# A change to a kernel

A Trainium2 kernel in Tile. Each change is traced through the code before it is run; then its result is given, and at the end why.

## The inputs

From the reference program:

~~~python
D_MODEL = 2048
BATCH = 1
SEQ = 512
DEPTH = 1
D_MIX = D_MODEL
HG_DK = 128
HG_DV = 128
HG_WIDTH = D_MIX // 2
HG_HEADS = HG_WIDTH // HG_DV
HG_QK = HG_HEADS * HG_DK
GDN_DK = 128
GDN_DV = 128
GDN_WIDTH = D_MIX - HG_WIDTH
GDN_HEADS = GDN_WIDTH // GDN_DV
GDN_QK = GDN_HEADS * GDN_DK
CONV_K = 4
CHUNK = 64
D_FF = 4 * D_MODEL
N_MOD = 6
EPS = 1e-6
HG_COLS = 2 * HG_QK + 2 * HG_WIDTH
GDN_CONV_CH = 2 * GDN_QK + GDN_WIDTH
GDN_COLS = GDN_CONV_CH + GDN_WIDTH + 2 * GDN_HEADS
IN_COLS = HG_COLS + GDN_COLS
kernel_name = "hybrid_hgrn2_gdn_parallel_heads_adaln"
_drawn_inputs = setup_inputs
def setup_inputs(seed: int = 0) -> dict:
    key = jax.random.key(seed)
    ks = jax.random.split(key, 20)
    f32 = jnp.float32
    nrm = lambda k, s, sc: jax.random.normal(k, s, f32) * sc
    gain = lambda k, s: 1.0 + 0.05 * jax.random.normal(k, s, f32)
    dtv = jnp.exp(jax.random.uniform(ks[13], (DEPTH, GDN_HEADS), f32, np.log(1e-3), np.log(1e-1)))
    return {
        "x": nrm(ks[0], (BATCH, SEQ, D_MODEL), 1.0),
        "c": nrm(ks[1], (BATCH, D_MODEL), 1.0),
        "w_ada": nrm(ks[2], (DEPTH, D_MODEL, N_MOD * D_MODEL), 0.5 * D_MODEL ** -0.5),
        "b_ada": nrm(ks[3], (DEPTH, N_MOD * D_MODEL), 0.02),
        "pre_mix_norm": gain(ks[4], (DEPTH, D_MODEL)),
        "post_mix_norm": gain(ks[5], (DEPTH, D_MODEL)),
        "pre_ffn_norm": gain(ks[6], (DEPTH, D_MODEL)),
        "post_ffn_norm": gain(ks[7], (DEPTH, D_MODEL)),
        "w_in": nrm(ks[8], (DEPTH, D_MODEL, IN_COLS), D_MODEL ** -0.5),
        "hg_lb_logits": nrm(ks[9], (DEPTH + 1, HG_HEADS, HG_DK), 0.5),
        "hg_norm": gain(ks[10], (DEPTH, HG_DV)),
        "gdn_conv_w": nrm(ks[11], (DEPTH, CONV_K, GDN_CONV_CH), CONV_K ** -0.5),
        "gdn_a_log": jnp.log(jax.random.uniform(ks[12], (DEPTH, GDN_HEADS), f32, 1.0, 16.0)),
        "gdn_dt_bias": dtv + jnp.log(-jnp.expm1(-dtv)),
        "gdn_norm": gain(ks[14], (DEPTH, GDN_DV)),
        "w_out": nrm(ks[15], (DEPTH, D_MIX, D_MODEL), D_MIX ** -0.5),
        "w_ff1": nrm(ks[16], (DEPTH, D_MODEL, D_FF), D_MODEL ** -0.5),
        "w_ff2": nrm(ks[17], (DEPTH, D_FF, D_MODEL), D_FF ** -0.5),
    }
def setup_inputs(seed=0):
    import zlib
    import numpy as np
    out = dict(_drawn_inputs(seed))
    spreads = {}
    factors = {'post_mix_norm': 3.543,
     'pre_ffn_norm': 3.63,
     'post_ffn_norm': 3.941,
     'hg_norm': 4.553,
     'gdn_norm': 5.726}
    for name, (base, spread) in spreads.items():
        noise = np.random.default_rng([zlib.crc32(name.encode()), seed]).standard_normal(out[name].shape)
        drawn = base * np.exp(spread * noise) if base else spread * noise
        out[name] = __import__('jax').numpy.asarray(drawn.astype(out[name].dtype))
    for name, factor in factors.items():
        out[name] = (out[name] * factor).astype(out[name].dtype)
    return out
~~~

## The kernel

This version passes the check below. Parts that the changes do not touch are left out, as marked.

~~~python
from contextlib import ExitStack
import concourse.bass as bass
import concourse.tile as tile
from concourse import mybir
from concourse._compat import with_exitstack
from concourse.masks import make_identity
F32 = mybir.dt.float32
F32R = mybir.dt.float32r
I16 = mybir.dt.int16
BF16 = mybir.dt.bfloat16
AF = mybir.ActivationFunctionType
ALU = mybir.AluOpType
P = 128
# ... lines 14 to 21 left out
NLAST = 5
# ... lines 23 to 31 left out
T = 512
D = 2048
KT = D // P
# ... lines 35 to 50 left out
GROUPS = [(0,), (1,)] + [(k, k + 1) for k in range(2, KT, 2)]
# ... lines 52 to 54 left out
def by_tiles(name, a):
    import numpy as np
    if name == "w_ada":
        w = a[0].reshape(P, KT, -1)
        out = []
        for g, j in SLOTS:
            n = len(GROUPS[g]) * P
            nr = 512 // n
            for seg in (1, 0):
                c0 = seg * D + GROUPS[g][0] * P
# ... lines 65 to 87 left out
def steps_of(key, n, k, quarter, ways):
    out = []
    for i in ORDER:
        for t in range(n):
            c, d, e = ((key, q, t) for q in ("11", "22", "12"))
            src = lambda j, q: quarter(q, t) if ways[j] == "dma" else (key, q, t)
            loads, raw, then = {
# ... lines 95 to 109 left out
def ff2_steps(jobs):
    out = []
    for s, (key, k, quarter) in enumerate(jobs):
        after = jobs[s + 1] if s + 1 < len(jobs) else None
        for i in ORDER3 if after is None else ORDER2:
            for t in range(2):
                c, d, e, f = ((key, q, t) for q in ("11", "22", "12", "n"))
                raw = {1: c, 2: (key, "21", t), 6: f, 5: c, 7: e, 3: d, 4: f}[i]
                loads = [(raw, quarter("21", t))] if i == 2 else []
                then = {1: [("dma", c, quarter("12", t))], 6: [("dma", f, quarter("21", t))]}.get(i, [])
                if after is not None and (i, t) in ((5, 1), (4, 0)):
                    l2, s2 = first_sums(after[0], 1 if i == 4 else 0, after[2])
                    loads, then = loads + l2, then + s2
                if s == 0 and (i, t) == (1, 0):
                    l2, s2 = first_sums(key, 1, quarter)
# ... lines 125 to 127 left out
class WeightStream:
    def __init__(self, nc, pool, plan, load_ahead, split_ahead, bufs):
        self.nc, self.pool, self.plan = nc, pool, plan
        self.la, self.sa, self.bufs = load_ahead, split_ahead, bufs
        self.on_get = None
        self.on_load = None
        self.alt = None
        self.pool_l = ()
        self.nl = self.ns = self.ng = 0
        self.raw, self.hl = {}, {}
# ... lines 138 to 150 left out
        self.slots = None
        self.spare = []
        self.pairs = [None]
    def _tag(self):
        key = self.loads[self.nl][0]
# ... lines 156 to 171 left out
    def _load(self):
        key, ap = self.loads[self.nl]
        e = self._tag()
        assert e is not None, key
        tag, pool, nb = e
        i = self.nt
        self.nt += 1
        self.held.setdefault(tag, []).append((key, i))
        if hasattr(pool, "tile"):
            raw = pool.tile([P, 1024], F32, tag=tag, name=f"raw{i}", bufs=nb)
        else:
            raw = pool
        self.nc.sync.dma_start(out=raw, in_=ap)
        self.raw[key] = raw
# ... lines 186 to 188 left out
    def _pair(self, i):
        kind = self.pairs.pop(0)
        self.pairs.append(kind)
        if kind is None:
            return (self.pool.tile([P, 1024], F32R, tag="wh", name=f"wh{i}", bufs=self.bufs[1]),
                    self.pool.tile([P, 1024], F32R, tag="wl", name=f"wl{i}", bufs=self.bufs[2]))
        if kind == "2":
            return (self.wide.tile([P, 1024], F32R, tag="wh2", name=f"wh{i}", bufs=1),
                    self.wide.tile([P, 1024], F32R, tag="wl2", name=f"wl{i}", bufs=1))
        w = self.wide.tile([P, 2048], F32R, tag=kind, name=f"w{i}", bufs=1)
        return w[:, :1024], w[:, 1024:]
    def _split(self):
        i = self.ns
        while self.nl < self.upto[i]:
            self._load()
        e = self.plan[i]
        step = e[1][0] == "step"
        key = e[3] if step else i
        raw = self.raw[key]
        self.uses[key] -= 1
        if not step and len(e) > 2:
            if isinstance(self.alt, list):
                h, lo = self.alt.pop(0)
            else:
                h, lo = (self.alt.tile([P, 1024], F32R, tag=t, name=f"{t}{i}", bufs=e[2]) for t in ("wh", "wl"))
        else:
# ... lines 215 to 221 stand in the diff
            lo.rearrange("p (k n) -> p k n", k=k),
        )
        self.ns += 1
        if step:
            for how, out, *src in e[4]:
                if out not in self.raw:
                    self.raw[out] = self.spare.pop(0)
                    self.spare.append(self.raw[out])
                o = self.raw[out]
                if how == "dma":
                    self.uses[out] -= 1
                    self.nc.gpsimd.dma_start(out=o, in_=src[0], accum_op=ALU.add)
                else:
                    for k_ in [out] + src:
                        self.uses[k_] -= 1
                    eng = self.nc.gpsimd if how == "pool" else self.nc.vector
                    eng.tensor_tensor(out=o, in0=self.raw[src[-1]], in1=self.raw[src[0]], op=ALU.add)
    def get(self, key):
        i = self.ng
        assert self.plan[i][0] == key, (self.plan[i][0], key)
        n = len(self.plan)
        st = min(n, i + 1 + (len(self.pairs) - 1 if len(self.pairs) > 1 else self.sa))
        if len(self.pairs) > 1:
            while self.ns < st:
                self._split()
            while self.nl < len(self.loads) and self._free():
                self._load()
        else:
            while self.nl < min(len(self.loads), self.upto[i] + self.la) and isinstance(self.loads[self.nl][0], int):
                self._load()
                while self.ns < min(self.nl, st):
                    self._split()
            while self.ns < st:
                self._split()
        self.ng += 1
        if self.on_get is not None:
            self.on_get()
        return self.hl.pop(i)
# ... lines 260 to 267 left out
):
    nc = tc.nc
    PSUM = bass.MemoryType.PSUM
    xf = x[0]
    outf = out[0]
    Wi = w_in[: KT * NH * P * 1024].rearrange("(i p n) -> i p n", p=P, n=1024)
    Wab = w_in[KT * NH * P * 1024 :].rearrange("(p n) -> p n", p=P)
    const = ctx.enter_context(tc.tile_pool(name="const", bufs=1))
    big = ctx.enter_context(tc.tile_pool(name="big", bufs=1))
    wpool = ctx.enter_context(tc.tile_pool(name="wpool", bufs=2))
    dram = ctx.enter_context(tc.tile_pool(name="dram", bufs=1, space=bass.MemoryType.DRAM))
    def wrow(W, r, nb):
        return W[r // 256 * 4 + nb], 2
    start_blocks, start_units = START_BLOCKS, START_UNITS
    NB_FF = DFF // P
    RB = 4
    NR = NB_FF // RB
    plan = []
    for i, (k0, nk, bls) in enumerate(start_units):
        plan.append((("in", i), (Wi[i], 8)))
    for i, col in enumerate(IN1_COLS):
# ... lines 289 to 294 stand in the diff
            for nb in nbs:
                e = (("out", r, nb), wrow(w_out, r * P, nb))
                other = (nb == 3 and i >= 8 - NLAST) or (nb == 0 and len(nbs) == 2 and i > 0)
                plan.append(e + (NLAST,) if other else e)
# ... lines 299 to 305 stand in the diff
        return lambda q, t: wrow(w_ff2, rs[t] * RB * P + (int(q[0]) - 1) * 256, m + 2 * (int(q[1]) - 1))[0]
    CHUNKS = [(0, NR - 1)] + [(r, r + 1) for r in range(1, NR - 1, 2)]
    for r in range(1, NR):
        plan += steps_of(("f1", r), 2, 8, f1_quarter(r), WAYS1)
    jobs = [(("s2", c_, m), 2, f2_quarter(rs, m)) for c_, rs in enumerate(CHUNKS) for m in range(2)]
    l2, s2 = first_sums(jobs[0][0], 0, jobs[0][2])
    e = plan[-2]
    plan[-2] = e[:2] + (e[2] + l2, e[3], e[4] + s2)
    plan += ff2_steps(jobs)
    psx = ctx.enter_context(tc.tile_pool(name="psx", bufs=1, space=PSUM))
    def bank(tag, name):
        return psx.tile([P, T], F32, tag=tag, name=name, bufs={"pj": PJ, "wg": 5 - PJ}.get(tag, 1))
    clock = [0.0]
    def mm(ps, lhsT, rhs, start=True, stop=True, cost=None, chain=False):
        nc.tensor.matmul(ps, lhsT=lhsT, rhs=rhs, start=start, stop=stop, skip_group_check=chain)
# ... lines 321 to 328 left out
    def tp(ps, in_):
        nc.tensor.transpose(out=ps, in_=in_, identity=ident)
        clock[0] += 0.107
    ws = WeightStream(nc, wpool, plan, 3, 1, (3, 2, 2, 3))
    ws.start()
    ident = const.tile([P, P], F32, name="ident")
    make_identity(nc, ident)
    ones = const.tile([P, P], F32, name="ones")
    nc.gpsimd.memset(ones, 1.0)
    onesr = const.tile([P, P], F32R, name="onesr")
    nc.gpsimd.tensor_copy(out=onesr, in_=ones)
# ... lines 340 to 381 left out
    hH = big.tile([P, KT, T], F32R, tag="hH", name="hH")
    hL = big.tile([P, KT, T], F32R, tag="hL", name="hL")
# ... lines 384 to 388 left out
    sc1f = const.tile([P, KT], F32, name="sc1f")
    shf = const.tile([P, KT], F32, name="shf")
# ... lines 391 to 431 left out
    def column_sum(ps, i, a, w, start=True, stop=True, cost=0.08, chain=False):
# ... lines 433 to 441 left out
    def mm3(ps, aH, aL, bH, bL, start, stop, chain=False):
        mm(ps, aH, bH, start, False, chain=chain)
        mm(ps, aH, bL, False, False, chain=chain)
        mm(ps, aL, bH, False, stop, chain=chain)
    partst = ExitStack()
    part_pool = partst.enter_context(tc.tile_pool(name="part", bufs=1))
# ... lines 448 to 453 left out
    def mt(tag, name, bufs=1, shape=(P, T), dt=F32):
# ... lines 455 to 460 left out
        nc.scalar.copy(out=up[:, 3:], in_=u)
# ... lines 462 to 513 left out
    sp = startst.enter_context(tc.tile_pool(name="start", bufs=1))
# ... lines 515 to 523 left out
    oT = big.tile([P, 16, T], F32, tag="y", name="xo")
# ... lines 525 to 546 left out
        nc.scalar.copy(out=convT, in_=pv[:, :96])
    pv = sm("pv")
    nc.tensor.transpose(out=pv[:, :114], in_=vec, identity=ident[:114, :114])
    nc.scalar.copy(out=vecT, in_=pv[:, :114])
# ... lines 551 to 571 left out
    junk = sp.tile([P, 1024], BF16, name="junkx")
    rstd = sp.tile([P, 4], F32, name="rstdx")
    stage = sp.tile([P, 4, T], F32, name="stage")
# ... lines 575 to 577 left out
    def x_thread():
        yield "xload", 0
        early[0] = bank("sg", "pt0")
        pr = bank("sh", "prx")
        def spread(tok, dg):
            ts = slice(tok * P, (tok + 1) * P)
            mm(pr[:, ts], ones, dg)
            nc.vector.tensor_copy(out=R1[:, ts], in_=pr[:, ts])
        for tok in range(4):
            for hf in range(2):
# ... lines 588 to 590 left out
                nc.scalar.activation(out=junk, in_=xn4[:, tok, hf * 1024 : (hf + 1) * 1024], func=AF.Square,
                                     accum_out=ssx2[:, hf, tok : tok + 1])
# ... lines 593 to 597 left out
            dg = sp.tile([P, P], F32, tag="dgx", bufs=2, name=f"dgx{tok}")
# ... lines 599 to 614 left out
            partial[bl] = part_pool.tile([P, T], F32, tag="part", bufs=6, name=f"part{nm}")
# ... lines 616 to 667 left out
        for kt in range(KT):
# ... lines 669 to 671 left out
        nc.scalar.copy(out=abT, in_=pab[:32, :])
# ... lines 673 to 793 left out
        for tok in range(4):
# ... lines 795 to 883 left out
    def halves(ps, lhsT, rhs, gs=(0, 1)):
# ... lines 885 to 893 left out
        ps = pj(f"pj{col}")
        for hf in range(2):
# ... lines 896 to 902 left out
        rs = mt("rs" + name[0], f"rs{name}", 1, (P, NCH))
# ... lines 904 to 925 left out
        junk = mt("junk", f"junk{h}", 1, (P, P), BF16)
# ... lines 927 to 932 left out
        kt = mt("kt", f"kt{h}", 2, (P, NCH, P))
# ... lines 934 to 947 left out
        rs = mt("ya", f"rsm{h}", 1, (P, NCH, P))
# ... lines 949 to 996 left out
    def gdn_rec(h):
# ... lines 998 to 1001 left out
        junk = mt("junkq", f"junkq{h}", 1, (P, P), BF16)
# ... lines 1003 to 1014 left out
        at = mt("at", f"at{h}", 1, (P, NCH, P))
# ... lines 1016 to 1037 left out
        for l, extra in ((4, values), (5, queries)):
            py = pw(f"py{h}_{l}")
            halves(py, lambda s, ch: Ap[s, ch, s], lambda s, ch: Ud[s, ch, :])
            Y = mt("ya", f"Y{h}_{l}", 1, (P, NCH, P))[:, :, :64]
# ... lines 1042 to 1057 left out
        nc.scalar.copy(out=U[:64, :, :64], in_=Ud[:64])
        nc.scalar.copy(out=U[64:, :, 64:], in_=Ud[64:])
        py = pw(f"py{h}_6")
        for ch in range(NCH):
            mm(py[:64, ch, :64], Ap[64:, ch, :64], Ud[64:, ch, :])
        Y = mt("ya", f"Y{h}_6", 1, (P, NCH, P))[:, :, :64]
# ... lines 1064 to 1070 left out
        kt, vb = d["kt"], d["vb"]
        sso = mt("sso", f"sso{h}", 1, (P, NCH))
        S = None
        for ch in range(NCH):
            cs = slice(ch * P, (ch + 1) * P)
            if ch == 0:
                R = vb[:, 0, :]
            else:
                p1 = pq(f"p1_{h}_{ch}")
                mm(p1, kT[:, cs], S)
                R = mt("R", f"R{h}_{ch}", 2, (P, P))
# ... lines 1082 to 1102 left out
            if ch < NCH - 1:
                S = Sn
# ... lines 1105 to 1117 left out
    def hg_rec(h):
        d = heads[("h", h)]
        f, KS, qs, QP, vT = (d[k] for k in ("f", "KS", "qs", "QP", "v"))
        at = mt("hat", f"hat{h}", 1, (P, NCH, P))
# ... lines 1122 to 1129 left out
        for l in range(7):
            b = 1 << l
            nb = T // (2 * b)
# ... lines 1133 to 1158 left out
        nc.scalar.copy(out=vk, in_=pv)
# ... lines 1160 to 1165 left out
        nc.scalar.copy(out=kk[:, : NCH - 1], in_=pk[:, : NCH - 1])
# ... lines 1167 to 1169 left out
        junk = mt("hjunk", f"hjunk{h}", 1, (P, P), BF16)
        S = None
        for ch in range(NCH):
            cs = slice(ch * P, (ch + 1) * P)
# ... lines 1174 to 1186 left out
            if ch < NCH - 1:
                S = Sn
# ... lines 1189 to 1198 left out
    gacc = []
    def ada_tile(name):
        return part_pool.tile([P, T], F32, tag="part", bufs=6, name=name)
# ... lines 1202 to 1206 left out
    def ada_rest():
# ... lines 1208 to 1211 left out
        def finish(seg, cb, acc):
# ... lines 1213 to 1218 left out
            dst, bias = (sc1f, b_scf) if seg == 4 else (shf, b_shf)
# ... lines 1220 to 1222 left out
            ks = slice(4 * cb, 4 * cb + 4)
# ... lines 1224 to 1245 left out
    def ada_gtf():
# ... lines 1247 to 1251 left out
            g = mids[0].tile([P, 2, T], F32R, tag="gs", bufs=1, name=f"gsplit{cb}")
# ... lines 1253 to 1260 left out
        for i in range(len(seq) + LOOK + 7):
# ... lines 1262 to 1264 left out
            if queue and i >= LOOK:
# ... lines 1266 to 1269 left out
                if r == KT - 1:
                    bgt = ada_tile(f"bgf{cb}")[0:1, :]
                    nc.sync.dma_start(out=bgt, in_=b_ada[:, 5 * D + cb * 512 : 5 * D + (cb + 1) * 512])
# ... lines 1273 to 1281 left out
    gsteps = ada_gtf()
    steps = ada_rest()
    pace = {"on": False, "n": 0, "done": 0}
    total = sum(1 for e in plan if e[0][0] == "in1") - 12
    def on_get():
# ... lines 1287 to 1289 left out
        while pace["done"] * total < pace["n"] * 198:
            pace["done"] += 1
            next(steps, None)
    ws.on_get = on_get
# ... lines 1294 to 1306 left out
            yield "started", 0
            yield 3.45
            yield from gdn_solve(h)
    def hg_thread():
        for h in range(NH):
            yield "hq", h
            yield "hpre", h
            yield 3.0
            yield from hg_rec(h)
            yield from hg_fin(h)
# ... lines 1317 to 1323 stand in the diff
            u = src0(*bl)
            if bl[1] == 0:
                (hpre if bl[0] == "h" else gpre)(bl[2], 0, u)
        for key, tok in (((*G0[2],), ("gpre", 0)), ((*G0[3],), ("gate_g", 0)), ((*H0[1],), ("started", 0)),
                         ((*H0[2],), ("hpre", 0)), ((*H0[3],), ("gate_h", 0))):
            if key in bls:
                tokens.add(tok)
    def fill_thread():
        for i, (k0, nk, bls) in enumerate(start_units):
            yield from start_unit(i)
            if k0 + nk < KT:
                continue
# ... lines 1336 to 1354 left out
        for i, (need, tok) in enumerate(((("hrec", 0), None), (("hrec", 0), None), (("hv", 0), ("hpre", 1)),
# ... lines 1356 to 1371 left out
        for _ in steps:
            pass
        ws.on_get = None
        for cb in range(4):
            cs = slice(cb * 512, (cb + 1) * 512)
            wp = ada_tile(f"wpost{cb}")
            nc.sync.dma_start(out=wp, in_=post_mix_norm[0, cs].partition_broadcast(P))
            ps = pj(f"pgw{cb}")
            mm(ps, ones, gacc[cb])
            nc.vector.tensor_tensor(out=gacc[cb], in0=ps, in1=wp, op=ALU.mult)
        def on_get():
            for _ in range(2):
                next(gsteps, None)
        ws.on_get = on_get
        ps3 = [pj(f"pout0_{tok}") for tok in range(3)]
# ... lines 1387 to 1395 stand in the diff
                out_mm(ps3[tok], w, r, tok, i == 0, i == 7)
                yield 0
        after.append(ps3)
    after = []
    oH = big.tile([P, 16, T], F32R, tag="hH", name="oH")
    oL = big.tile([P, 16, T], F32R, tag="hL", name="oL")
    ET = mybir.EngineType
    fill = [fill_thread(), None]
    clock[0] = dma[0] = X_IN
    ws.on_load = on_load
    with tc.manual_schedule(engines={ET.PE, ET.Activation, ET.SP}):
        run([ada_thread(), x_thread(), mod_thread()], fill, True, SLACK1)
    startst.close()
    pools["mix"] = mixst.enter_context(tc.tile_pool(name="mix", bufs=1))
    with tc.manual_schedule(engines={ET.PE, ET.SP}):
        run([gdn_thread(), hg_thread(), solve_thread()], fill, False, SLACK)
    mixst.close()
    mixAst.close()
    x2d = dram.tile([T, D], F32, name="x2d")
    gd = [dram.tile([7, P, 2, T], F32, name=f"gd{r}") for r in range(NR)]
    with ExitStack() as st:
# ... lines 1417 to 1453 stand in the diff
        for nb in range(1, 4):
            ps4 = [bank("pj", f"pout{nb}_{tok}") for tok in range(3)] + [bank("sg", f"pout{nb}_3")]
            n = 8 if nb < 3 else 8 - NLAST
            for i, r in enumerate(OUT_PAIRS[:n]):
                if nb == 1:
                    out_mm(ps03, ws.get(("out", r, 0)), r, 3, i == 0, i == 7)
                w = ws.get(("out", r, nb))
                for tok in range(4):
                    out_mm(ps4[tok], w, r, tok, i == 0, i == 7)
# ... lines 1463 to 1521 stand in the diff
        def ybank(name):
            return bank("wg", name)
        def zbank(name):
# ... lines 1525 to 1533 stand in the diff
            G = gslots(r)
            nc.vector.tensor_tensor(out=S[:, 0], in0=G[:, 3], in1=G[:, 0], op=ALU.subtract)
            nc.vector.scalar_tensor_tensor(out=S[:, 1], in0=S[:, 0], scalar=-1.0, in1=G[:, 1],
                                           op0=ALU.mult, op1=ALU.subtract)
            nc.vector.tensor_tensor(out=S[:, 2], in0=G[:, 1], in1=G[:, 0], op=ALU.subtract)
            nc.vector.scalar_tensor_tensor(out=S[:, 3], in0=S[:, 1], scalar=-1.0, in1=G[:, 2],
                                           op0=ALU.mult, op1=ALU.subtract)
        def split_to(src, H, L):
            nc.scalar.copy(out=H.bitcast(F32R), in_=src)
            nc.vector.tensor_tensor(out=L.bitcast(F32R), in0=src, in1=H.bitcast(F32), op=ALU.subtract)
        parts = {}
        def g_split(r, grp):
            G = gslots(r)
            if grp == 0:
                for u in range(2):
                    split_to(S[:, 2 * u : 2 * u + 2], Yv[:, 12 + 2 * u : 14 + 2 * u], S[:, 2 * u : 2 * u + 2])
                parts[(r, 0)] = [(0, 4, 0, Yv[:, 12:16]), (0, 4, 1, S)]
                return
            for u in (slice(0, 1), slice(1, 3)):
                split_to(G[:, 1:4][:, u], Yv[:, 12:15][:, u], G[:, 1:4][:, u])
            parts[(r, 1)] = [(4, 7, 0, Yv[:, 12:15]), (4, 7, 1, G[:, 1:4])]
        def g_last(i):
# ... lines 1556 to 1563 left out
            elif i == 4:
                nc.vector.tensor_tensor(out=S[:, 0], in0=G[:, 3], in1=G[:, 0], op=ALU.subtract)
                nc.vector.scalar_tensor_tensor(out=S[:, 1], in0=S[:, 0], scalar=-1.0, in1=G[:, 1],
                                               op0=ALU.mult, op1=ALU.subtract)
                to(6, S[:, 1])
                nc.vector.tensor_tensor(out=S[:, 2], in0=G[:, 1], in1=G[:, 0], op=ALU.subtract)
                to(5, S[:, 0])
                nc.vector.scalar_tensor_tensor(out=S[:, 3], in0=S[:, 1], scalar=-1.0, in1=G[:, 2],
                                               op0=ALU.mult, op1=ALU.subtract)
                to(7, S[:, 2])
                to(3, S[:, 3])
        def g_store(r, grp):
            for i0, i1, h, v in parts.pop((r, grp)):
                nc.sync.dma_start(out=gd[r][i0:i1, :, h, :].rearrange("s p n -> p s n"),
                                  in_=v.rearrange("p s j n -> p s (j n)"))
        A = {}
        def h_sums():
            bufs = {i: (xbuf(i, 0, f"h{i}H"), xbuf(i, 1, f"h{i}L")) for i in (5, 6, 7)}
            for i in bufs:
                A[i] = tuple(b.rearrange("p (k n) -> p k n", k=8) for b in bufs[i])
# ... lines 1584 to 1626 stand in the diff
                if j < 2:
                    for t in range(2):
                        nc.scalar.activation(out=G[:, 1 - t, j, :], in_=v[:, t, :], func=AF.Relu)
                else:
                    nc.scalar.activation(out=G[:, 2:4, j - 2, :], in_=v, func=AF.Relu)
            squared(G[:, 0:4])
            g_sums(0)
            g_split(0, 0)
        def ff1(r):
            G = gslots(r)
            xs = [xbank(f"px{r}_{u}") for u in range(2)]
            ys, es = [None] * 2, [stage(f"e{r}_{u}", (P, 4, 256)) for u in range(2)]
            for idx, i in enumerate(ORDER):
# ... lines 1640 to 1645 left out
                if r == NR - 1:
                    if idx == 4:
                        n2 = [fp.tile([P, 2048], F32, tag=t, bufs=1, name=f"n2{t}") for t in ("x51", "x61")]
                        ws.spare = [n[:, 1024 * u : 1024 * u + 1024] for n in n2 for u in range(2)]
                    for n in {1: (0,), 3: (1, 2), 4: (3,), 5: (4,), 6: (5, 6)}.get(idx, ()):
                        load_c(0, n)
                    if idx == 6:
                        g_last(7)
                        n3 = fp.tile([P, 2048], F32, tag="x71", bufs=1, name="n3")
                        ws.slots += [(f"x71{u}", n3[:, 1024 * u : 1024 * u + 1024], 1) for u in range(2)]
                        ws.pairs = ["x60", "x70"] + ws.pairs
                for u in range(2):
                    wH, wL = ws.get(("f1", r, i, u))
# ... lines 1659 to 1667 left out
                    for k in range(8):
                        mm3(ps, wH[:, k, :], wL[:, k, :], A[i][0][:, k, :], A[i][1][:, k, :],
# ... lines 1670 to 1718 left out
        def ff2s(c, m, end=False):
# ... lines 1720 to 1725 left out
            for idx, i in enumerate(ORDER3 if final else ORDER2):
# ... lines 1727 to 1730 left out
                if i in (1, 6, 7, 4):
                    pss_ = xs
                elif i == 2:
                    pss_ = [zbank(f"qz{c}_{m}_{tb}") for tb in range(2)]
                else:
                    if i == 5:
                        held["y"] = [ybank(f"qy{c}_{m}_{tb}") for tb in range(2)]
                    pss_ = held["y"]
                w, b = {}, cs_[(c, i)]
                last = (c, m, i) == (len(CHUNKS) - 1, 1, ORDER2[-1])
                for t, tb in ((0, 0), (1, 0), (0, 1), (1, 1)) if last else ((0, 0), (0, 1), (1, 0), (1, 1)):
# ... lines 1742 to 1744 left out
                    if True:
                        ts = slice(tb * P, (tb + 1) * P)
# ... lines 1747 to 1766 left out
        xr, Gf, junk, zl = [], [], [], []
# ... lines 1768 to 1775 left out
        def spots(tok, q0, q1):
            cs = slice(q0 * 512, q1 * 512)
            xv = xr[tok][q0 // 2][:, q0 % 2 * 512 : (q1 - q0 + q0 % 2) * 512]
            return y2[:, tok, cs], xv, outf[tok * P : (tok + 1) * P, cs]
        def add_norm(tok, q0, q1, by=nc.sync):
# ... lines 1781 to 1811 left out
                    tail = [fp.tile([P, 1024], F32, tag="rc", bufs=4, name=f"tail{u}") for u in range(2)]
# ... lines 1813 to 1858 left out
        with tc.manual_schedule(engines={ET.PE, ET.SP}):
            ff1_plain()
        with tc.manual_schedule(engines={ET.PE, ET.SP, ET.Pool}):
# ... lines 1862 to 1866 left out
        with tc.manual_schedule(engines={ET.PE, ET.SP, ET.DVE, ET.Activation, ET.Pool}):
# ... lines 1868 to 1892 left out
~~~

## The check

Each version is built for the chip and then run in the instruction-level simulator with its race detector on. The run must end, and the outputs must be finite and agree with the reference within bounds. A version can fail by a data race, a semaphore race, a deadlock, NaN or inf, wrong values, a read of memory that it has not written, or a refusal by the build. The simulator fills memory that was never written with NaN and refuses most reads of bytes that still belong to an earlier tile. Tile gives a tile its slot at its first write; tiles of one tag take their slots in the order in which the code first writes them, while other ready work may be reordered; a deadlock over slots is found when the kernel is built.

## Change 1, to the kernel above

~~~diff
--- before.py
+++ after.py
@@ -215,7 +215,7 @@
             h, lo = self._pair(i)
         self.cast = self.nc.scalar.copy(out=h, in_=raw).ins
         eng = self.nc.gpsimd if i in self.pool_l else self.nc.vector
-        eng.tensor_tensor(out=lo, in0=raw, in1=h.bitcast(F32), op=ALU.subtract)
+        self.sub = eng.tensor_tensor(out=lo, in0=raw, in1=h.bitcast(F32), op=ALU.subtract).ins
         k = e[1][1]
         self.hl[i] = (
             h.rearrange("p (k n) -> p k n", k=k),
@@ -289,6 +289,7 @@
         for hf in range(2):
             plan.append((("in1", col, hf), (Wi[len(start_units) + 2 * i + hf], 8)))
     OUT_PAIRS = [8, 0, 10, 2, 12, 4, 14, 6]
+    HSLOT = {r + i: 2 * n + i for n, r in enumerate(OUT_PAIRS) for i in (0, 1)}
     SLOT = dict(zip([r + i for r in OUT_PAIRS for i in (0, 1)], [i for i in range(16) if i % 4] + [0, 4, 8, 12]))
     for nbs in ((0,), (0, 1), (2,), (3,)):
         for i, r in enumerate(OUT_PAIRS):
@@ -299,7 +300,7 @@
     for a in range(2):
         for j in range(RB):
             e = (("f1p", j, a), (w_ff1[2 * j + a], 8))
-            plan.append(e + (1,) if (a, j) == (0, 1) else e)
+            plan.append(e + (NLAST,) if a == 0 and j >= 2 else e)
     def f1_quarter(r):
         return lambda q, t: w_ff1[2 * (RB * r + t + 2 * (int(q[1]) - 1)) + int(q[0]) - 1]
     def f2_quarter(rs, m):
@@ -1317,7 +1318,7 @@
     def out_mm(ps, w, r, tok, start, stop):
         ts = slice(tok * P, (tok + 1) * P)
         for i in range(2):
-            mm3(ps, oH[:, SLOT[r + i], ts], oL[:, SLOT[r + i], ts], w[0][:, i, :], w[1][:, i, :],
+            mm3(ps, oH[:, HSLOT[r + i], ts], oL[:, HSLOT[r + i], ts], w[0][:, i, :], w[1][:, i, :],
                 start and i == 0, stop and i == 1)
     def finish(bls):
         for bl in sorted(bls, key=lambda b: b[2] != C_GG and b[2] in (C_GQ, C_GV)):
@@ -1387,9 +1388,9 @@
         for i, r in enumerate(OUT_PAIRS):
             for j in (r, r + 1):
                 yield ("gfin", j - 8) if r >= 8 else ("hfin", j)
-                sl = SLOT[j]
-                nc.scalar.copy(out=oH[:, sl, :], in_=oT[:, sl, :])
-                nc.vector.tensor_tensor(out=oL[:, sl, :], in0=oT[:, sl, :], in1=oH[:, sl, :].bitcast(F32),
+                sl, hl = SLOT[j], HSLOT[j]
+                nc.scalar.copy(out=oH[:, hl, :], in_=oT[:, sl, :])
+                nc.vector.tensor_tensor(out=oL[:, hl, :], in0=oT[:, sl, :], in1=oH[:, hl, :].bitcast(F32),
                                         op=ALU.subtract)
             w = ws.get(("out", r, 0))
             for tok in range(3):
@@ -1417,37 +1418,154 @@
         mp = st.enter_context(tc.tile_pool(name="mid", bufs=1))
         ws.alt = mp
         mids.append(mp)
-        z = big.tile([P, 4, D], F32, tag="y", name="z")
+        z = big.tile([P, 16, T], F32, tag="y", name="z")
+        hA, hB = (o.rearrange("p s n -> p (s n)").rearrange("p (b k n) -> p b k n", b=4, k=8) for o in (oH, oL))
+        pss_ = []
         ssy = mp.tile([P, 4, 4], F32, name="ssy")
         ssm = mp.tile([P, 2, 4], F32, name="ssm")
         rsm = mp.tile([P, 2, 4], F32, name="rsm")
         junk = mp.tile([P, 1024], BF16, name="junkm")
         def scaled(ps, tok, nb):
             nc.scalar.activation(out=junk[:, :512], in_=ps, func=AF.Square, accum_out=ssy[:, tok, nb : nb + 1])
-            nc.vector.tensor_tensor(out=z[:, tok, nb * 512 : (nb + 1) * 512], in0=ps, in1=gacc[nb], op=ALU.mult)
+            nc.vector.tensor_tensor(out=z[:, 4 * nb + tok, :], in0=ps, in1=gacc[nb], op=ALU.mult)
         def post_norm(tok):
             nc.vector.tensor_reduce(out=ssm[:, 0, tok : tok + 1], in_=ssy[:, tok, :],
                                     axis=mybir.AxisListType.X, op=ALU.add)
             rsqrt_to(rsm[:, 0, tok : tok + 1], ssm[:, 0, tok : tok + 1], 1.0 / D, EPS)
-        def residual(tok):
+        xrs = {}
+        def fetch(tok):
             for hf in range(2):
-                xr = mp.tile([P, 1024], F32, tag="xr", bufs=3, name=f"xr{tok}_{hf}")
-                cs = slice(hf * 1024, (hf + 1) * 1024)
-                nc.sync.dma_start(out=xr, in_=xf[tok * P : (tok + 1) * P, cs])
-                nc.vector.scalar_tensor_tensor(out=z[:, tok, cs], in0=z[:, tok, cs], scalar=rsm[:, 0, tok : tok + 1],
-                                               in1=xr, op0=ALU.mult, op1=ALU.add)
-                nc.scalar.activation(out=junk, in_=z[:, tok, cs], func=AF.Square,
-                                     accum_out=ssy[:, tok, hf : hf + 1])
+                xrs[tok, hf] = mp.tile([P, 1024], F32, tag="xr", bufs=4, name=f"xr{tok}_{hf}")
+                nc.sync.dma_start(out=xrs[tok, hf], in_=xf[tok * P : (tok + 1) * P, hf * 1024 : (hf + 1) * 1024])
+        def add_row(tok, hf):
+            v = xrs[tok, hf].rearrange("p (q n) -> p q n", q=2)
+            nc.vector.scalar_tensor_tensor(out=v, in0=z[:, 8 * hf + tok : 8 * hf + tok + 5 : 4, :],
+                                           scalar=rsm[:, 0, tok : tok + 1], in1=v, op0=ALU.mult, op1=ALU.add)
+        def square_row(tok, hf):
+            nc.scalar.activation(out=junk, in_=xrs[tok, hf], func=AF.Square, accum_out=ssy[:, tok, hf : hf + 1])
+        def root(tok):
             nc.vector.tensor_tensor(out=ssm[:, 1, tok : tok + 1], in0=ssy[:, tok, 0:1], in1=ssy[:, tok, 1:2],
                                     op=ALU.add)
             rsqrt_to(rsm[:, 1, tok : tok + 1], ssm[:, 1, tok : tok + 1], 1.0 / D, EPS)
-        def pre_norm(tok):
-            dg = mp.tile([P, P], F32, tag="dg", name=f"dg{tok}", bufs=2)
-            nc.vector.tensor_scalar(out=dg, in0=ident, scalar1=rsm[:, 1, tok : tok + 1], scalar2=None, op0=ALU.mult)
-            if tok == 0:
-                after.append(bank("wh", "pr"))
-            nc.tensor.matmul(after[1][:, tok * P : (tok + 1) * P], lhsT=ones, rhs=dg, start=True, stop=True)
-            nc.sync.dma_start(out=x2d[tok * P : (tok + 1) * P, :], in_=z[:, tok, :])
+            for hf in range(2):
+                nc.sync.dma_start(out=x2d[tok * P : (tok + 1) * P, hf * 1024 : (hf + 1) * 1024], in_=xrs[tok, hf])
+        def row(tok, q):
+            v, rs = xrs[tok, q // 2][:, q % 2 * 512 : (q % 2 + 1) * 512], rsm[:, 1, tok : tok + 1]
+            if q % 2 == 0:
+                nc.vector.tensor_scalar(out=z[:, 4 * q + tok, :], in0=v, scalar1=rs, scalar2=None, op0=ALU.mult)
+            else:
+                nc.scalar.activation(out=z[:, 4 * q + tok, :], in_=v, func=AF.Copy, scale=rs)
+        tbank = {}
+        def turn(kt, toks):
+            q, n = kt // 4, len(toks)
+            key = (kt // 2, toks[0]) if n == 2 else kt
+            if key not in tbank:
+                tags = ("wg", "wg", "sh", "wg") if n == 2 and toks[0] == 0 else ("wg", "wg", "sh", "sg")
+                tbank[key] = bank(tags[(kt // 2 if n == 2 else kt) % 4], f"pm{kt}_{toks[0]}")
+            o = kt % 2 * 256 if n == 2 else 0
+            for i, tok in enumerate(toks):
+                nc.tensor.transpose(out=tbank[key][:, o + i * P : o + (i + 1) * P],
+                                    in_=z[:, 4 * q + tok, kt % 4 * P : (kt % 4 + 1) * P], identity=ident)
+        def half(kt, t):
+            ps = tbank[kt // 2, 2 * t][:, kt % 2 * 256 : (kt % 2 + 1) * 256].rearrange("p (a n) -> p a n", a=2)
+            q = kt // 4
+            h = z[:, 4 * q + 2 * t : 4 * q + 2 * t + 2, kt % 4 * P : (kt % 4 + 1) * P]
+            H, L = (v[:, 3 * t, kt, :].rearrange("p (a n) -> p a n", a=2) for v in (hA, hB))
+            nc.scalar.activation(out=h, in_=ps, func=AF.Identity, scale=sc1f[:, kt : kt + 1], bias=shf[:, kt : kt + 1])
+            nc.scalar.copy(out=H, in_=h)
+            nc.vector.tensor_tensor(out=L, in0=h, in1=H.bitcast(F32), op=ALU.subtract)
+        def part(j, t, w, k):
+            mm3(pss_[j][:, t * 256 : (t + 1) * 256], w[0][:, k, :], w[1][:, k, :], hA[:, 3 * t, k, :],
+                hB[:, 3 * t, k, :], t == 0 and k == 0, False, True)
+        def last_block(ps4, wl_):
+            n = 8 - NLAST
+            def mms(tok, lo=0, hi=NLAST):
+                for i in range(lo, hi):
+                    out_mm(ps4[tok], wl_[i], OUT_PAIRS[n + i], tok, False, i == NLAST - 1)
+            def begin(tok):
+                scaled(ps4[tok], tok, 3)
+                post_norm(tok)
+            w = [ws.get(("f1p", 0, 0))]
+            ws.alt = [(mp.tile([P, 1024], F32R, tag="gs", bufs=1, name="w2h"),
+                       mp.tile([P, 1024], F32R, tag="wx", bufs=1, name="w2l"))]
+            w.append(ws.get(("f1p", 1, 0)))
+            ws.sa = 0
+            w.append(ws.get(("f1p", 2, 0)))
+            ws.alt = mp
+            mms(0)
+            begin(0)
+            for hf in range(2):
+                add_row(0, hf)
+                square_row(0, hf)
+            mms(1)
+            root(0)
+            begin(1)
+            for q in range(4):
+                row(0, q)
+            fetch(2)
+            for hf in range(2):
+                add_row(1, hf)
+                square_row(1, hf)
+            mms(2)
+            root(1)
+            row(1, 0)
+            row(1, 1)
+            begin(2)
+            for i in range(NLAST):
+                mms(3, i, i + 1)
+                if i < 4:
+                    turn(2 * i, (0, 1))
+                    turn(2 * i + 1, (0, 1))
+                if i == 2:
+                    half(0, 0)
+                    add_row(2, 0)
+                    half(1, 0)
+                    add_row(2, 1)
+            half(2, 0)
+            square_row(2, 0)
+            half(3, 0)
+            square_row(2, 1)
+            row(1, 2)
+            root(2)
+            half(4, 0)
+            begin(3)
+            half(5, 0)
+            half(6, 0)
+            fetch(3)
+            add_row(3, 0)
+            half(7, 0)
+            row(2, 1)
+            square_row(3, 0)
+            add_row(3, 1)
+            row(2, 0)
+            square_row(3, 1)
+            root(3)
+            pss_.extend(bank(t, f"pf0_{j}") for j, t in enumerate(("pj", "pj", "pj", "wh")))
+            for k in range(8):
+                for j in range(3):
+                    part(j, 0, w[j], k)
+            row(3, 0)
+            row(3, 1)
+            for kt in range(4):
+                turn(kt, (2, 3))
+            for k in range(8):
+                half(k, 1)
+                if k < 4:
+                    row(k % 2 + 2, 2)
+                    row((1, 2, 3, 3)[k], 3) if k < 3 else None
+                for j in range(3):
+                    part(j, 1, w[j], k)
+                if k + 4 < 8:
+                    turn(k + 4, (2, 3))
+                if k == 5:
+                    ws._split()
+            w3 = ws.get(("f1p", 3, 0))
+            turn(8, range(4))
+            for k in range(8):
+                mm3(pss_[3].rearrange("p (t n) -> p t n", t=2), w3[0][:, k, :], w3[1][:, k, :], hA[:, 0:4:3, k, :],
+                    hB[:, 0:4:3, k, :], k == 0, False, True)
+                if k in (1, 3, 5):
+                    turn(9 + k // 2, range(4))
         for tok in range(3):
             scaled(after[0][tok], tok, 0)
         ps03 = bank("sh", "pout0_3")
@@ -1463,59 +1581,37 @@
             if nb == 1:
                 scaled(ps03, 3, 0)
             wl_ = [ws.get(("out", r, nb)) for r in OUT_PAIRS[n:]]
-            for tok in range(4):
-                for i, r in enumerate(OUT_PAIRS[n:]):
-                    out_mm(ps4[tok], wl_[i], r, tok, False, i == NLAST - 1)
-                if nb < 3:
+            if nb < 3:
+                for tok in range(4):
                     scaled(ps4[tok], tok, nb)
-                    continue
-                if tok >= 1:
-                    residual(tok - 1)
-                scaled(ps4[tok], tok, nb)
-                post_norm(tok)
-                if tok >= 2:
-                    pre_norm(tok - 2)
-        for _ in gsteps:
-            pass
-        ws.on_get = None
-        residual(3)
-        pre_norm(2)
-        pre_norm(3)
+                continue
+            for _ in gsteps:
+                pass
+            ws.on_get = None
+            fetch(0)
+            fetch(1)
+            with tc.manual_schedule(engines={ET.PE, ET.SP, ET.DVE, ET.Activation}):
+                last_block(ps4, wl_)
     partst.close()
     with ExitStack() as st:
         fp = st.enter_context(tc.tile_pool(name="ff", bufs=1))
         def stage(name, shape=(P, 1024)):
             return fp.tile(list(shape), F32, tag="st", bufs=2, name=name)
-        R = fp.tile([P, T], F32, tag="wl2", bufs=1, name="R")
-        nc.vector.tensor_copy(out=R, in_=after[1])
-        hs = [fp.tile([P, 1024], F32, tag=t, bufs=nb, name=f"hs{t}{i}") for t, nb in (("rc", 4), ("raw2", 3), ("wh2", 1))
-              for i in range(nb)]
         PLACE = {1: 0, 2: 1, 4: 2, 3: 3}
         def xbuf(i, q, name):
             return fp.tile([P, 2048], F32R, tag=f"x{i}{q}", bufs=1, name=name)
-        x50 = xbuf(5, 0, "wa")
-        ws.alt = [(x50[:, :1024], x50[:, 1024:])]
-        for kt in range(KT):
-            ps = bank(("wg", "wg", "sh", "sg")[kt % 4], f"pm{kt}")
-            for tok in range(4):
-                nc.tensor.transpose(out=ps[:, tok * P : (tok + 1) * P], in_=z[:, tok, kt * P : (kt + 1) * P],
-                                    identity=ident)
-            if kt == 0:
-                hA = big.tile([P, 4, 8, 256], F32R, tag="hH", name="hA")
-                hB = big.tile([P, 4, 8, 256], F32R, tag="hL", name="hB")
-            ht = stage(f"h2t{kt}", (P, T))
-            nc.vector.scalar_tensor_tensor(out=ht, in0=ps, scalar=sc1f[:, kt : kt + 1], in1=R,
-                                           op0=ALU.mult, op1=ALU.mult)
-            h = hs[kt // 2][:, kt % 2 * T : (kt % 2 + 1) * T]
-            nc.scalar.activation(out=h, in_=ht, func=AF.Identity, bias=shf[:, kt : kt + 1])
-            q = slice(0, 4, 3) if kt < 8 else slice(1, 3)
-            h2 = h.rearrange("p (t n) -> p t n", t=2)
-            nc.scalar.copy(out=hA[:, q, kt % 8, :], in_=h2)
-            eng = nc.gpsimd if kt % 3 == 2 else nc.vector
-            eng.tensor_tensor(out=hB[:, q, kt % 8, :], in0=h2, in1=hA[:, q, kt % 8, :].bitcast(F32), op=ALU.subtract)
-        Y = big.tile([P, 8192], F32, tag="y", name="Y")
+        hs = [fp.tile([P, 1024], F32, tag="rc", bufs=4, name=f"hs{i}") for i in range(4)]
+        def full(kt):
+            h = hs[kt // 2 - 4][:, kt % 2 * T : (kt % 2 + 1) * T]
+            nc.scalar.activation(out=h, in_=tbank[kt], func=AF.Identity, scale=sc1f[:, kt : kt + 1],
+                                 bias=shf[:, kt : kt + 1])
+            h = h.rearrange("p (t n) -> p t n", t=2)
+            H, L = (v[:, 1:3, kt - 8, :] for v in (hA, hB))
+            nc.scalar.copy(out=H, in_=h)
+            nc.vector.tensor_tensor(out=L, in0=h, in1=H.bitcast(F32), op=ALU.subtract)
+        Y = z.rearrange("p s n -> p (s n)")
         y2 = Y.rearrange("p (t n) -> p t n", t=4)
-        nx, ny, nz = [0], [0], [0]
+        nx, ny, nz = [4], [0], [0]
         def xbank(name):
             nx[0] += 1
             return bank(("pj", "pj", "pj", "wh")[(nx[0] - 1) % 4], name)
@@ -1525,9 +1621,9 @@
             nz[0] += 1
             return bank(("sg", "sh")[nz[0] % 2], name)
         Yv = Y.rearrange("p (s j n) -> p s j n", s=16, j=2)
-        S = Yv[:, 8:12]
+        S = Yv[:, 4:8]
         def gslots(r):
-            return Yv[:, r % 2 * 4 : r % 2 * 4 + 4]
+            return Yv[:, 0:4] if r % 2 else Yv[:, 8:12]
         def squared(v):
             nc.scalar.activation(out=v, in_=v, func=AF.Square)
         def g_sums(r):
@@ -1584,43 +1680,50 @@
             for i, b in PLACE.items():
                 A[i] = (hA[:, b], hB[:, b])
             for kp in range(4):
-                v0, v1 = (hs[kp + d].rearrange("p (k t n) -> p k t n", k=2, t=2) for d in (0, 4))
+                c0 = kp % 2 * 256
+                v0, v1 = ([v.rearrange("p a (k n) -> p k a n", k=2) for v in
+                           (z[:, 4 * (kp // 2) + 2 * t : 4 * (kp // 2) + 2 * t + 2, c0 : c0 + 256] for t in range(2))],
+                          [hs[kp].rearrange("p (k t a n) -> p k t a n", k=2, t=2, a=2)[:, :, t] for t in range(2)])
                 s1, s2 = (stage(f"hsum{kp}_{d}", (P, 2, 2, 256)) for d in range(2))
-                nc.vector.tensor_tensor(out=s1[:, 0], in0=v1[:, :, 1, :], in1=v0[:, :, 1, :], op=ALU.subtract)
-                nc.vector.scalar_tensor_tensor(out=s1[:, 1], in0=s1[:, 0], scalar=-1.0, in1=v0[:, :, 0, :],
-                                               op0=ALU.mult, op1=ALU.subtract)
-                nc.vector.tensor_tensor(out=s2[:, 0], in0=v0[:, :, 0, :], in1=v0[:, :, 1, :], op=ALU.subtract)
-                nc.vector.scalar_tensor_tensor(out=s2[:, 1], in0=s1[:, 1], scalar=-1.0, in1=v1[:, :, 0, :],
-                                               op0=ALU.mult, op1=ALU.subtract)
+                (a0, a1), (b0, b1) = ([s[:, i].rearrange("p k (a n) -> p k a n", a=2) for i in range(2)] for s in (s1, s2))
+                nc.vector.tensor_tensor(out=a0, in0=v1[1], in1=v0[1], op=ALU.subtract)
+                nc.vector.scalar_tensor_tensor(out=a1, in0=a0, scalar=-1.0, in1=v0[0], op0=ALU.mult, op1=ALU.subtract)
+                nc.vector.tensor_tensor(out=b0, in0=v0[0], in1=v0[1], op=ALU.subtract)
+                nc.vector.scalar_tensor_tensor(out=b1, in0=a1, scalar=-1.0, in1=v1[0], op0=ALU.mult, op1=ALU.subtract)
                 ks = slice(2 * kp, 2 * kp + 2)
-                for i, src, eng in ((5, s1[:, 0], nc.vector), (6, s1[:, 1], nc.vector), (7, s2[:, 0], nc.gpsimd),
-                                    (3, s2[:, 1], nc.gpsimd)):
+                for i, src in ((5, s1[:, 0]), (6, s1[:, 1]), (7, s2[:, 0]), (3, s2[:, 1])):
                     H, L = A[i]
                     nc.scalar.copy(out=H[:, ks, :], in_=src)
-                    eng.tensor_tensor(out=L[:, ks, :], in0=src, in1=H[:, ks, :].bitcast(F32), op=ALU.subtract)
+                    nc.vector.tensor_tensor(out=L[:, ks, :], in0=src, in1=H[:, ks, :].bitcast(F32), op=ALU.subtract)
                 yield
         def ff1_plain():
-            pss_ = [xbank(f"pf0_{j}") for j in range(RB)]
             halves_ = h_sums()
-            def part(j, a, w, k):
-                q = slice(1, 3) if a else slice(0, 4, 3)
-                mm3(pss_[j].rearrange("p (t n) -> p t n", t=2), w[0][:, k, :], w[1][:, k, :], hA[:, q, k, :],
-                    hB[:, q, k, :], a == 0 and k == 0, a == 1 and k == 7)
-            w0, w1 = ws.get(("f1p", 0, 0)), ws.get(("f1p", 1, 0))
+            def part(j, w, k):
+                mm3(pss_[j].rearrange("p (t n) -> p t n", t=2), w[0][:, k, :], w[1][:, k, :], hA[:, 1:3, k, :],
+                    hB[:, 1:3, k, :], False, k == 7, True)
+            with tc.manual_schedule(engines={ET.DVE, ET.Activation}):
+                for kt in range(8, KT):
+                    full(kt)
+                    if kt < 12:
+                        turn(kt + 4, range(4))
+                    if kt in (8, 9):
+                        ws._split()
+            w = [ws.get(("f1p", j, 1)) for j in range(2)]
             for k in range(8):
-                for j, w in ((0, w0), (1, w1)):
-                    part(j, 0, w, k)
-            for a in range(2):
-                for j in range(2 - 2 * a, RB):
-                    if a == 1:
-                        next(halves_)
-                    if a == 1 and j == RB - 1:
-                        ws.wide = fp
-                        ws.slots = [("raw", wpool, 3), ("raw2", fp, 3)]
-                        ws.pairs = [None, "2", None]
-                    w = ws.get(("f1p", j, a))
-                    for k in range(8):
-                        part(j, a, w, k)
+                for j in range(2):
+                    part(j, w[j], k)
+            ws.sa = 1
+            ws.wide = fp
+            ws.slots = [("raw", wpool, 3), ("raw2", fp, 3)]
+            ws.pairs = ["2", None, None]
+            next(halves_)
+            next(halves_)
+            for j in range(2, RB):
+                w = ws.get(("f1p", j, 1))
+                with tc.issue_after(ws.sub):
+                    next(halves_)
+                for k in range(8):
+                    part(j, w, k)
             G = gslots(0)
             for j in range(RB):
                 v = pss_[j].rearrange("p (t n) -> p t n", t=2)
~~~

### Trace

1. The hunks in order.
 - `_split`: the subtraction's instruction is kept as `self.sub`.
 - `HSLOT`: a second slot map, 2n+i by position in `OUT_PAIRS`.
 - Plan: `("f1p", 2, 0)` and `("f1p", 3, 0)` carry a third element.
 - `out_mm` and the oH/oL writers: indexed by `HSLOT`; oT stays on `SLOT`.
 - Mid block: `z` becomes [P,16,T], and `hA`/`hB` are views of oH/oL. `residual` and `pre_norm` become `fetch`, `add_row`, `square_row`, `root`, `row`, `turn`, `half`, `part` and `last_block`. Tag `xr` has bufs=4, and banks wg/sh/sg/pj/wh are used.
 - nb loop: block 3 runs `last_block` with PE, SP, DVE and Activation in written order.
 - FF start: `hs` is four `rc` tiles, `full` handles kt 8..15, `Y` is a view of z, and `nx` starts at 4.
 - `S` and `gslots` change slots.
 - `h_sums` and `ff1_plain` read new views, and the second halves of the products follow there.

2. `HSLOT`. n=0 gives 8→0, 9→1; n=3 gives 2→6, 3→7; n=7 gives 6→14, 7→15. Writer (`oH[:, hl, :]`) and reader (`oH[:, HSLOT[r + i], ts]`) agree, and the source remains `oT[:, sl, :]`. The map is a bijection over 16 slots, so this closes.

3. Do the `hA` views overwrite oH data still needed? Block b covers slots 4b..4b+3. `half(kt, 0)` writes b=0, slots 0..3, which are pairs n=0 and 1. Block 3's first `8 - NLAST` = 3 pairs (slots 0..5) have run for all four tokens before `last_block`. The remaining pairs use slots 6..15. `half(k, 1)` writes slots 12..15 after the last `mms(3, i, i + 1)`. `full` writes slots 4..11 later still. No value is lost.

4. z indices. `scaled` writes slot 4nb+tok. `add_row(3, 1)` reads `11:16:4`, slots 11 and 15, which are q=2 and 3 of token 3. `begin(tok)` precedes every `add_row(tok, .)`, so `ssy[:, tok, :]` holds four written columns when `post_norm` reduces it. `square_row` overwrites columns 0 and 1 only afterwards. This closes.

5. PSUM tiles of the transposes. For tokens (0,1), the keys of kt 0..7 take wg, wg, sh, wg. `PJ` is not printed; `ps3` holds three `pj` banks at once, and with PJ=3 the tag `wg` has two banks. The third wg tile is first written by `turn(6, (0, 1))` at i=3. The first one's readers `half(0, 0)` and `half(1, 0)` stand at i=2, so it can be freed. For tokens (2,3), the sg tile at kt=6 follows `begin(3)`, which reads ps4[3]. `turn(8, ...)` follows all halves. No cycle here.

6. Accumulation bits. `part(j, 0, w, 0)` starts with `t == 0 and k == 0`. By the Trainium skill on PSUM, that first matmul clears the bits of the whole 2 KiB bank over the written quadrants, so columns 256..511 are overwritten by their first unflagged matmul and added to afterwards. For j=3 the start covers both halves at k=0. In `ff1_plain` every product has start False and stop at k=7. This closes.

7. Rows. The k loop calls row(2,2), row(3,2), then row(2,2) and row(3,2) again. Does the repeat spoil data? `row` reads xrs and writes z, and xrs is unchanged, so the same values are written again, before `turn(8, range(4))`. With k<3 come row(1,3), row(2,3), row(3,3). All four tokens have q=2 and q=3 by the end. The values are right, but the places of these reads matter for `xr`.

8. Tag `xr`, bufs=4, [P,1024] F32. First writes by `fetch`, in order: (0,0), (0,1), (1,0), (1,1), (2,0), (2,1), (3,0), (3,1).
 - `fetch(2)` follows `row(0, q)` for q 0..3 and the two x2d stores in `root(0)`. Both tiles of token 0 have no later accessor, so (2,0) and (2,1) obtain slots.
 - `fetch(3)` stands after `half(6, 0)`. It needs two more slots. Tile (1,0) has accessors `add_row`, `square_row`, a store, row(1,0) and row(1,1), all earlier; it is freed and serves (3,0).
 - Tile (1,1) has accessors row(1,2), earlier, and row(1,3).

9. Where is row(1,3)? The calls before `fetch(3)` for token 1 are `row(1, 0)`, `row(1, 1)` and `row(1, 2)`. The only call with q=3 is `row((1, 2, 3, 3)[k], 3)` at k=0, after `fetch(3)`, after `square_row(3, 1)`, and after `root(3)`. It reads `xrs[1, 1][:, 512:1024]`. So at the first write of (3,1) the four slots hold (1,1), (2,0), (2,1) and (3,0).

10. Could another slot free up for (3,1)? (2,0) is read by row(2,0) and row(2,1). row(2,1) is on ACT, as q is odd, and stands before `square_row(3, 0)`. row(2,0) is on DVE, after `add_row(3, 1)`:
~~~python
            row(2, 1)
            square_row(3, 0)
            add_row(3, 1)
            row(2, 0)
            square_row(3, 1)
~~~
 `add_row(3, 1)` needs the DMA into (3,1), so DVE cannot reach row(2,0) first. (2,1) is read by row(2,2) and row(2,3) in the k loop, later. (3,0) is read by row(3,0) and row(3,1), later as well. Every candidate release lies behind the fetch.

11. Can the scheduler move row(1,3) forward? The call is under `tc.manual_schedule(engines={ET.PE, ET.SP, ET.DVE, ET.Activation})`, which fixes written order on those engines. row(1,3) takes the odd branch, `nc.scalar.activation`, on ACT. On ACT it stands behind `square_row(3, 1)`, which reads (3,1) after `add_row(3, 1)` wrote it, which needs the fetch. The cycle is: DMA into (3,1) → slot of (1,1) → row(1,3) on ACT → `square_row(3, 1)` → `add_row(3, 1)` on DVE → DMA into (3,1). No semaphore timing breaks it.

12. Remaining places, briefly. `h_sums` at kp=3 reads z slots 4..7, columns 256..511, which `half(6, .)` and `half(7, .)` wrote; `hs[3]` holds kt 14 and 15. Shapes [P,2,2,128] agree on all operands. `S` on slots 4..7 and `gslots(0)` on 8..11 are written after those reads, with z one tile, so dependencies follow. `ws.alt` holds one pair, taken by f1p 2 when `("f1p", 1, 0)` is fetched, and `ws.sa = 0` prevents a second pop before `ws.alt = mp`. Nothing earlier stops the build among the printed lines; the pool total cannot be formed.

13. Weighing. Data layout, bank reuse and accumulation trace through. The slot cycle over `xr` is certain on every schedule, since both compute engines involved and SP are pinned to written order. The forecast is a deadlock over slots, found when the kernel is built, at the first write of `xr3_1`.

Verdict before the run: it deadlocks (chance of passing: 3 in 100).

### Result

The version was refused by the build.

~~~text
AssertionError: scalar_tensor_tensor: in1 lowers to [[8192, 128], [128, 2], [512, 2], [1, 128]], which has 3 free dimensions of more than one element; the compiler back end takes at most two besides the partition dimension (contiguous dimensions merge: slice or rearrange the operand so that they do, or issue one scalar_tensor_tensor per outer index) (the compiler back end: "ScalarTensorTensor instruction requires 2D or 3D inputs")
  line 1992, in kernel: hybrid_layer_kernel(tc, *args)
  line 1963, in hybrid_layer_kernel: ff1_plain()
  line 1719, in ff1_plain: next(halves_)
  line 1690, in h_sums: nc.vector.scalar_tensor_tensor(out=a1, in0=a0, scalar=-1.0, in1=v0[0], op0=ALU.mult, op1=ALU.subtract)
~~~

## Trying a fix

The refused operand is `in1=v0[0]` of the first `scalar_tensor_tensor` in `h_sums`. The change takes `v0` from `z` and rearranges it to `p k a n`: `k` steps 128, `a` steps 512 and `n` steps 1. Counts 2, 2, 128 do not merge, which gives three free dimensions where two are allowed. The `b1` operation passes the rule: in `v1[0]`, `a` and `n` merge to 256, and the other operands are contiguous. One operation per `k` leaves steps 512 and 1. The `tensor_tensor` reading `v0[1]` was accepted. Separately, steps 9 to 11 hold: `xr3_1` needs the slot of `xr1_1`, whose reader `row(1, 3)` stands behind `square_row(3, 1)` on Activation. Building stopped before that could show, so `row(1, 3)` moves before `fetch(3)`.

~~~diff
--- before.py
+++ after.py
@@ -1527,4 +1527,5 @@
             square_row(2, 1)
             row(1, 2)
+            row(1, 3)
             root(2)
             half(4, 0)
@@ -1553,5 +1554,5 @@
                 if k < 4:
                     row(k % 2 + 2, 2)
-                    row((1, 2, 3, 3)[k], 3) if k < 3 else None
+                    row(k + 1, 3) if k in (1, 2) else None
                 for j in range(3):
                     part(j, 1, w[j], k)
@@ -1688,5 +1689,7 @@
                 (a0, a1), (b0, b1) = ([s[:, i].rearrange("p k (a n) -> p k a n", a=2) for i in range(2)] for s in (s1, s2))
                 nc.vector.tensor_tensor(out=a0, in0=v1[1], in1=v0[1], op=ALU.subtract)
-                nc.vector.scalar_tensor_tensor(out=a1, in0=a0, scalar=-1.0, in1=v0[0], op0=ALU.mult, op1=ALU.subtract)
+                for k_ in range(2):
+                    nc.vector.scalar_tensor_tensor(out=a1[:, k_], in0=a0[:, k_], scalar=-1.0, in1=v0[0][:, k_],
+                                                   op0=ALU.mult, op1=ALU.subtract)
                 nc.vector.tensor_tensor(out=b0, in0=v0[0], in1=v0[1], op=ALU.subtract)
                 nc.vector.scalar_tensor_tensor(out=b1, in0=a1, scalar=-1.0, in1=v1[0], op0=ALU.mult, op1=ALU.subtract)
~~~

Each new operation has two free dimensions in `v0[0][:, k_]` and writes its own contiguous part of `a1`, with the same values. The earlier `row(1, 3)` needs only `root(1)`, writes z slot 13 after `add_row(1, 1)` has read it, and frees the last `xr` slot that `fetch(3)` needs. No space is added. The risk is a further fault in left-out code, such as the pool total or another slot order; passing is more likely than not. Chance of passing: 72 in 100.

The patched version passed the check.

The run confirms that the patched version builds and passes the check; it was not run on a chip. The patch cures the refusal at its source and adds one instruction per `kp`: `a1` now takes two. The move of `row(1, 3)` was not tested alone. No run showed the `xr` deadlock, so it rests on the written order, and the pass shows only that none remains.

## Why change 1 failed

The limit of two free dimensions comes from the message, and it is applied after merging: two dimensions merge only where the outer step equals the inner step times the inner count. Before the change both `v0` and `v1` were views of `hs` tiles, so `v0[:, :, 0, :]` had a `k` step of 512 over one run of 256: two dimensions. The change put the two `a` parts in different slots of `z`.

The second rule is that a tile of a tag gets its slot at its first write, once every accessor of some earlier tile in that slot can finish. An accessor that is pinned behind the new tile's own readers on one engine closes a cycle where no other slot of the tag can be freed first. Before the change each `xr` tile was read only by its own `residual`, so no later token's tile stood in front of a release. No run showed this cycle.

On a chip. The build refuses this version, so no program exists and nothing reaches a chip.

The trace in hindsight. Step 12 went wrong at "Nothing earlier stops the build among the printed lines." Its sentence "Shapes [P,2,2,128] agree on all operands" compares counts; the strides were not worked out, so whether dimensions merge was not asked. The shape [P, 16, T] of `z` and the printed `rearrange` give them; the limit itself is taken from the message.

Step 13 ranked the `xr` cycle first. The refusal arose while `h_sums` was being traced, whereas scheduling is done on leaving the context, so the cycle was never tested. Steps 8 to 11 hold against the printed order and give a likely real second fault. The patched version does not have it: `row(1, 3)` stands right after `row(1, 2)`, before `fetch(3)`.

To carry over. When a change feeds `scalar_tensor_tensor` from a rearranged strided view, write out each operand's [step, count] list, merge what is contiguous, and count the free dimensions left; agreeing shapes do not settle it. Rank a refusal met while the kernel is traced ahead of a slot deadlock found at scheduling.
